# A change to a kernel

A Trainium2 kernel in Tile for eight cores. Each change is traced through the code before it is run; then its result is given, and at the end why.

## The inputs

From the reference program:

~~~python
D_MODEL = 1024
BATCH = 1
SEQ = 1024
DEPTH = 1
D_MIX = D_MODEL
D_SSM = D_MIX // 2
SSM_GROUP = 16
N_SSM_GROUPS = D_SSM // SSM_GROUP
SSM_STATE = 64
N_DIR = 2
D_FOURIER = D_MIX - D_SSM
N_FOURIER_HEADS = 4
FOURIER_HEAD_DIM = D_FOURIER // N_FOURIER_HEADS
D_FF = 2816
CONV_WIDTH = 3
RMS_EPS = 1e-6
DT_MIN = 1e-3
DT_MAX = 1e-1
kernel_name = "hymba_style_s5_fnet_convffn_encoder"
_drawn_inputs = setup_float32
def setup_float32(seed: int = 0) -> dict:
    key = jax.random.key(0)
    ks = jax.random.split(key, 24)
    f32 = jnp.float32
    G, P, H = N_SSM_GROUPS, SSM_STATE, SSM_GROUP
    def nrm(k, shape, scale):
        return jax.random.normal(k, shape, f32) * scale
    x = jax.random.normal(ks[0], (BATCH, SEQ, D_MODEL), f32)
    g_mix = 1.0 + nrm(ks[1], (DEPTH, D_MODEL), 0.02)
    w_in = nrm(ks[2], (DEPTH, D_MODEL, D_MIX), D_MODEL ** -0.5)
    ssm_lam_re = -0.5 * jnp.exp(nrm(ks[3], (DEPTH, N_DIR, G, P), 0.05))
    n_idx = jnp.arange(P, dtype=f32)
    ssm_lam_im = math.pi * n_idx + nrm(ks[4], (DEPTH, N_DIR, G, P), 0.01)
    ssm_log_dt = jax.random.uniform(ks[5], (DEPTH, N_DIR, G), f32,
                                    math.log(DT_MIN), math.log(DT_MAX))
    b_scale = (2.0 * H) ** -0.5
    ssm_b_re = nrm(ks[6], (DEPTH, N_DIR, G, P, H), b_scale)
    ssm_b_im = nrm(ks[7], (DEPTH, N_DIR, G, P, H), b_scale)
    c_scale = P ** -0.5
    ssm_c_re = nrm(ks[8], (DEPTH, N_DIR, G, H, P), c_scale)
    ssm_c_im = nrm(ks[9], (DEPTH, N_DIR, G, H, P), c_scale)
    ssm_d = nrm(ks[10], (DEPTH, D_SSM), 1.0)
    w_glu = nrm(ks[11], (DEPTH, D_SSM, D_SSM), D_SSM ** -0.5)
    b_glu = nrm(ks[12], (DEPTH, D_SSM), 0.02)
    w_fourier = nrm(ks[13], (DEPTH, N_FOURIER_HEADS, FOURIER_HEAD_DIM, FOURIER_HEAD_DIM),
                    FOURIER_HEAD_DIM ** -0.5)
    w_out = nrm(ks[14], (DEPTH, D_MIX, D_MODEL), D_MIX ** -0.5)
    g_ffn = 1.0 + nrm(ks[15], (DEPTH, D_MODEL), 0.02)
    w_up = nrm(ks[16], (DEPTH, D_MODEL, 2 * D_FF), D_MODEL ** -0.5)
    conv_w = nrm(ks[17], (DEPTH, CONV_WIDTH, 2 * D_FF), CONV_WIDTH ** -0.5)
    conv_b = nrm(ks[18], (DEPTH, 2 * D_FF), 0.02)
    w_down = nrm(ks[19], (DEPTH, D_FF, D_MODEL), D_FF ** -0.5)
    g_final = 1.0 + nrm(ks[20], (D_MODEL,), 0.02)
    return {
        "x": x, "g_mix": g_mix, "w_in": w_in,
        "ssm_lam_re": ssm_lam_re, "ssm_lam_im": ssm_lam_im, "ssm_log_dt": ssm_log_dt,
        "ssm_b_re": ssm_b_re, "ssm_b_im": ssm_b_im, "ssm_c_re": ssm_c_re, "ssm_c_im": ssm_c_im,
        "ssm_d": ssm_d, "w_glu": w_glu, "b_glu": b_glu, "w_fourier": w_fourier,
        "w_out": w_out, "g_ffn": g_ffn, "w_up": w_up, "conv_w": conv_w, "conv_b": conv_b,
        "w_down": w_down, "g_final": g_final,
    }
def setup_float32(seed=0):
    import zlib
    import numpy as np
    out = dict(_drawn_inputs(seed))
    spreads = {}
    factors = {'g_mix': 4.707,
     'ssm_lam_re': 8.0,
     'b_glu': 8.0,
     'g_ffn': 4.033,
     'conv_b': 4.046,
     'g_final': 2.95}
    for name, (base, spread) in spreads.items():
        noise = np.random.default_rng([zlib.crc32(name.encode()), seed]).standard_normal(out[name].shape)
        drawn = base * np.exp(spread * noise) if base else spread * noise
        out[name] = __import__('jax').numpy.asarray(drawn.astype(out[name].dtype))
    for name, factor in factors.items():
        out[name] = (out[name] * factor).astype(out[name].dtype)
    return out
def setup_inputs():
    return {k: jnp.asarray(v).astype(jnp.bfloat16) for k, v in setup_float32(0).items()}
~~~

## The kernel

This version passes the check below. Parts that the changes do not touch are left out, as marked.

~~~python
import math
import ml_dtypes
import numpy as np
import concourse.bass as bass
from concourse import mybir
from concourse.libnrt import get_dma_mask_from_physical
from concourse.replica_groups import PhysicalAddress, logical_to_physical_core_id
AF = mybir.ActivationFunctionType
ALU = mybir.AluOpType
BF = mybir.dt.bfloat16
F32 = mybir.dt.float32
ALL = ("core_a", "core_b", "hbm")
GROUPS = [list(range(8))]
TWO_PI = 2.0 * math.pi
NFF = 11
NPRE = 5
NOWN = 4
NDN = 4
EPS = 1e-6
MAGIC = 12582912.0
TURN = 2.0 * math.pi * (1 - 1e-6)
C_ID, C_CC, C_SC, C_IOTA, C_ALT = 0, 128, 256, 384, 512
C_END = 514
def input_shard_spec():
    return {
        "ssm_lam_re": (None, None, ALL, None),
        "ssm_lam_im": (None, None, ALL, None),
        "ssm_log_dt": (None, None, ALL),
        "ssm_b_re": (None, None, ALL, None, None),
        "ssm_b_im": (None, None, ALL, None, None),
        "ssm_c_re": (None, None, ALL, None, None),
        "ssm_c_im": (None, None, ALL, None, None),
        "ssm_d": (None, ALL),
        "w_fourier": (None, ("core_a", "core_b"), None, "hbm"),
    }
# ... lines 36 to 48 left out
    cs = np.concatenate([np.cos(ang), np.sin(ang)], 2) / 32
# ... lines 50 to 54 left out
def _route(arm, rank):
    base = arm.logical - arm.logical % 8
    dst = logical_to_physical_core_id(base + rank)
    return PhysicalAddress.from_phys(dst), get_dma_mask_from_physical(arm.pa.phys, dst)
def kernel(tc, ins, outs):
    nc = tc.nc
    V, S, G, T = nc.vector, nc.scalar, nc.gpsimd, nc.tensor
    out = outs[0]
    c_np, cs_np, ed_np = _constants()
    cst_d = nc.inline_tensor(c_np, "cst")
    cs_d = nc.inline_tensor(cs_np, "cstab")
    ed_d = nc.inline_tensor(ed_np, "edge")
    pid = nc.sync.partition_id()
    x_d = ins["x"]
    with tc.sbuf_pool(name="wp", bufs=1) as wp, tc.psum_pool(name="ps", bufs=8) as pp:
        def ps(shape, dt=F32):
            return pp.tile(shape, dt, tag="b", name="b")
        sp = wp
        def sb(shape, dt, name, pool=None):
            return (pool or sp).tile(shape, dt, name=name, tag=name)
        wup = [sb([128, 2, 1408], BF, f"wup{k}", wp) for k in range(8)]
        wout = sb([128, 8, 1024], BF, "wout", wp)
        wglu = sb([128, 4, 512], BF, "wglu", wp)
        cst = sb([128, C_END], BF, "cst_sb", wp)
        gfin = sb([128, 1024], BF, "gfin", wp)
        vec = sb([128, 96], F32, "vec", wp)
        bgh = sb([128, 4], F32, "bgh", wp)
        xown = sb([128, 1024], BF, "xown", wp)
        xh = sb([128, 1024], BF, "xh", wp)
        hsel = sb([128, 130], BF, "hsel", wp)
        zz = sb([64, 8, 130], BF, "zz", wp)
        yf = sb([64, 8, 130], BF, "yf", wp)
        zP = sb([128, 4, 130], BF, "zP", wp)
        fP = sb([128, 4, 130], BF, "fP", wp)
        hid = sb([128, 128], BF, "hid", wp)
        zg = sb([128, 4, 130], BF, "zg", wp)
        gt = sb([128, 4, 130], BF, "gt", wp)
        ones = sb([128, 128], BF, "ones", wp)
        hT = sb([128, 8, 130], BF, "hT", wp)
        hg = sb([128, 8, 130], BF, "hg", wp)
        hn = sb([128, 8, 130], BF, "hn", wp)
        hp = sb([128, 8, 130], BF, "hp", wp)
        sq = sb([128, 8, 130], BF, "sq", wp)
        mhalf = sb([128, 8], F32, "mhalf", wp)
        dum = sb([128, 2], F32, "dum", wp)
        ident = cst[:, C_ID : C_ID + 128]
        with tc.sbuf_pool(name="fp", bufs=1) as fp:
            sp = fp
            xr = sb([128, 8, 1024], BF, "xr")
            xT = sb([128, 8, 8, 128], BF, "xT")
            ET = mybir.EngineType
# ... lines 106 to 118 left out
                in_=ins["ssm_lam_im"][0].rearrange("d g p -> g d p"),
            )
            S.activation(dum[:, 0:1], dum[:, 1:2], AF.Exp)
            nc.sync.dma_start(out=cst[:], in_=cst_d[:, :])
            win = sb([128, 8, 192], BF, "win")
            w_in = ins["w_in"][0].rearrange("(k p) c -> p k c", p=128)
            wf = sb([128, 64], BF, "wf")
            gmx = sb([128, 8], BF, "gmx")
            G.dma_start(out=wf[:], in_=ins["w_fourier"][0, 0])
            nc.sync.dma_start(out=win[:, :, 64:192], in_=w_in[:, :, bass.ds((pid // 2) * 128 + 512, 128)])
            G.dma_start(out=gmx[:], in_=ins["g_mix"][0].rearrange("(k p) -> p k", p=128))
            bst = sb([128, 2, 4, 16], BF, "bst")
            for ri, nm in enumerate(("ssm_b_re", "ssm_b_im")):
                for d in range(2):
                    G.dma_start(
                        out=bst[64 * d : 64 * d + 64, ri],
                        in_=ins[nm][0, d].rearrange("g p h -> p g h"),
                    )
            cstg = sb([64, 2, 2, 64], BF, "cstg")
            for ri, nm in enumerate(("ssm_c_re", "ssm_c_im")):
                S.dma_start(
                    out=cstg[:, ri], in_=ins[nm][0].rearrange("d g h p -> (g h) d p")
                )
            xv = x_d[0].rearrange("(c j) d -> c j d", j=8)
            for j in range(8):
                nc.sync.dma_start(out=xr[:, j, :], in_=xv[:, j, :])
                if j == 1:
                    nc.sync.dma_start(out=win[:, :, 0:64], in_=w_in[:, :, bass.ds(pid * 64, 64)])
            dcol = sb([128, 4], BF, "dcol")
            dc1 = sb([16, 4], BF, "dc1")
            G.dma_start(out=dc1[:], in_=ins["ssm_d"][0].rearrange("(g h) -> h g", h=16))
            cs = sb([128, 8, 1024], BF, "cs")
            vB = sb([128, 128], BF, "vB")
            half = pid % 2
            cw_rows = ins["conv_w"][0].rearrange("k c -> (k c)")
            cw_rows = cw_rows.rearrange("(q s t p) -> s q t p", s=2, t=11, p=128)
            cb_rows = ins["conv_b"][0].rearrange("(q s t p) -> s q t p", s=2, t=11, p=128)
            bgl = sb([128, 4], BF, "bgl")
            V.memset(xh[:], 0.0)
            V.memset(hsel[:], 0.0)
            small = [
                (bgl[:], ins["b_glu"][0].rearrange("(p m) -> p m", m=4)),
                (hsel[0:2, :].unsqueeze(1), ed_d[:, bass.ds(pid, 1), :]),
                (xh[0:1, :], x_d[0, bass.ds((pid * 128 + 1023) % 1024, 1), :]),
                (xh[1:2, :], x_d[0, bass.ds((pid * 128 + 128) % 1024, 1), :]),
            ]
            for q in range(6):
                small.append((vB[11 * q : 11 * q + 11, :], cw_rows[bass.ds(half, 1), q].rearrange("s t p -> (s t) p")))
            for q in range(2):
                small.append(
                    (vB[66 + 11 * q : 77 + 11 * q, :], cb_rows[bass.ds(half, 1), q].rearrange("s t p -> (s t) p"))
                )
            small.append((vB[88:96, :], ins["g_ffn"][0].rearrange("(t p) -> t p", p=128)))
            def load_small(n):
                for _ in range(n):
                    o, i = small.pop(0)
                    nc.sync.dma_start(out=o, in_=i)
            for h in range(2):
                nc.sync.dma_start(out=cs[:, 4 * h : 4 * h + 4], in_=cs_d[:, 4 * h : 4 * h + 4, :])
                load_small(3)
            nc.sync.dma_start(out=wglu[:], in_=ins["w_glu"][0].rearrange("(p k) c -> p k c", k=4))
            load_small(1)
            wo = ins["w_out"][0].rearrange("(h p k) c -> h p k c", h=2, k=4)
            for h in (1, 0):
                nc.sync.dma_start(out=wout[:, 4 * h : 4 * h + 4], in_=wo[h])
                load_small(3)
            nc.sync.dma_start(out=xown[:], in_=x_d[0, bass.ds(pid * 128, 128), :])
            nc.sync.dma_start(out=gfin[:], in_=ins["g_final"].rearrange("(o d) -> o d", o=1).to_broadcast([128, 1024]))
            wu = ins["w_up"][0].rearrange("(k p) (b s c) -> s k p b c", p=128, b=2, s=2)
            wd = ins["w_down"][0].rearrange("(s t p) c -> s t p c", s=2, p=128)
            def load_up(k):
                for b in range(2):
                    nc.sync.dma_start(
                        out=wup[k][:, b, :], in_=wu[bass.ds(half, 1), k, :, b, :].rearrange("s p c -> (s p) c")
                    )
            for k in range(NPRE):
                load_up(k)
            V.memset(ones[:], 1.0)
            V.memset(zz[:, 0, 0:1], 0.0)
            V.memset(zz[:, 7, 129:130], 0.0)
            V.memset(yf[:, 0, 0:1], 0.0)
            V.memset(yf[:, 7, 129:130], 0.0)
            V.memset(mhalf[:], -0.5)
            X = sb([128, 2, 4, 128], BF, "X")
            V.memset(X[0:64, :, :, 0:1], 0.0)
            V.memset(X[64:128, :, :, 127:128], 0.0)
            bpad = sb([128, 2, 4, 240], BF, "bpad")
            CW = sb([128, 2, 4, 17, 16], BF, "CW")
            V.memset(bpad[:], 0.0)
            V.memset(CW[0:64, :, :, 0:8, :], 0.0)
            V.memset(CW[64:128, :, :, 9:17, :], 0.0)
            NQ = 9
            Wc = sb([128, 8, 192], BF, "Wc")
            ss = sb([128, 8], F32, "ss")
            rinv = sb([128, 8], F32, "rinv")
            utok = gt[:].rearrange("p a b -> p (a b)")[:, 0:512].rearrange("p (g j h) -> p g j h", g=4, j=8)
            pq = sb([128, 8, 128], BF, "pq")
            junk = sq[:].rearrange("p a b -> p (a b)")[:, 0:1024]
            tps, pjs = {}, {}
            def x_transpose(j):
                tps[j] = ps([128, 8, 128], BF)
                for k in range(8):
                    T.transpose(tps[j][:, k, :], xr[:, j, 128 * k : 128 * k + 128], ident)
            def x_square(j):
                S.activation(junk, xr[:, j, :], AF.Square, accum_out=ss[:, j : j + 1])
            def x_evict(j):
                V.tensor_copy(xT[:, j], tps[j][:])
            def rstd(h):
                s_ = slice(4 * h, 4 * h + 4)
                G.tensor_scalar(rinv[:, s_], ss[:, s_], 1.0 / 1024, EPS, ALU.mult, ALU.add)
                G.tensor_tensor(rinv[:, s_], rinv[:, s_], mhalf[:, 0:4], ALU.pow)
            def project(jp):
                pjs[jp] = ps([128, 2, 192])
                for jj in range(2):
                    for k in range(8):
                        T.matmul(
                            pjs[jp][:, jj, :], xT[:, 2 * jp + jj, k, :], Wc[:, k, :], start=k == 0, stop=k == 7
                        )
            def evict_u(jp):
                V.tensor_mul(
                    utok[:, :, 2 * jp : 2 * jp + 2, :].rearrange("c g j h -> c j g h"),
                    pjs[jp][:, :, 0:64].rearrange("c j (g h) -> c j g h", h=16),
                    rinv[:, 2 * jp : 2 * jp + 2].unsqueeze(2).unsqueeze(3).to_broadcast([128, 2, 4, 16]),
                )
            def evict_v(jp):
                for jj in range(2):
                    j = 2 * jp + jj
                    S.activation(pq[:, j, :], pjs[jp][:, jj, 64:192], AF.Identity, scale=rinv[:, j : j + 1])
            V.tensor_copy(
                pst[64:68, :].rearrange("g (d p) -> g d p", d=2),
                ld4[64:68, :].unsqueeze(2).to_broadcast([4, 2, 64]),
            )
            pps = ps([128, 128], BF)
            T.transpose(pps[:], pst[:], ident)
            prm = sb([128, 3, 4], F32, "prm")
            V.tensor_copy(prm[:], pps[:, 0:96].rearrange("p (k c) -> p k c", k=3)[:, :, 0:4])
# ... lines 255 to 260 left out
            den = sb([128, 4], F32, "den")
            V.tensor_mul(ab[:], lam, dt[:].unsqueeze(1).to_broadcast([128, 2, 4]))
            V.tensor_add(den[:], lsq[:, 0], lsq[:, 1])
            qio = cst[:, C_IOTA : C_IOTA + NQ].unsqueeze(2).to_broadcast([128, NQ, 4])
            aq = sb([128, NQ, 4], F32, "aq")
            V.tensor_scalar_mul(ab[:, 1, :], ab[:, 1, :], 1.0 / TWO_PI)
            V.tensor_mul(aq[:], qio, ab[:, 0, :].unsqueeze(1).to_broadcast([128, NQ, 4]))
            eq = sb([128, NQ, 4], F32, "eq")
            S.activation(eq[:], aq[:], AF.Exp)
            th = sb([128, 2, NQ, 4], F32, "th")
            rd = sb([128, 2, NQ, 4], F32, "rd")
            V.tensor_mul(th[:, 1], qio, ab[:, 1, :].unsqueeze(1).to_broadcast([128, NQ, 4]))
            V.reciprocal(den[:], den[:])
            V.tensor_scalar_add(th[:, 0], th[:, 1], 0.25)
            li = sb([128, 2, 4], F32, "li")
            V.tensor_mul(li[:], lam, den[:].unsqueeze(1).to_broadcast([128, 2, 4]))
            V.tensor_scalar(rd[:], th[:], MAGIC, MAGIC, ALU.add, ALU.subtract)
            V.tensor_sub(th[:], th[:], rd[:])
            sc = sb([128, 2, NQ, 4], F32, "sc")
            S.activation(sc[:], th[:], AF.Sin, scale=TURN)
            rot = sb([128, 2, 4, 128], F32, "rot")
            kk = sb([128, 2, 4, 128], F32, "kk")
            cio = cst[:, C_IOTA : C_IOTA + 128].unsqueeze(1).to_broadcast([128, 4, 128])
            V.tensor_mul(rot[:, 1], cio, th[:, 1, 8, :].unsqueeze(2).to_broadcast([128, 4, 128]))
            rdec = sb([128, 4, 128], F32, "rdec")
            G.tensor_copy(rdec[:], eq[:, 8, :].unsqueeze(2).to_broadcast([128, 4, 128]))
            G.memset(rdec[:, :, 0:1], 0.0)
            G.tensor_scalar_add(rot[:, 0], rot[:, 1], 0.25)
            G.tensor_scalar(kk[:, 0], rot[:, 0], MAGIC, MAGIC, ALU.add, ALU.subtract)
            G.tensor_sub(rot[:, 0], rot[:, 0], kk[:, 0])
            ab_ps = ps([128, 128])
            T.matmul(ab_ps[:, 0:64], cst[:, C_CC : C_CC + 128], wf[:], start=True, stop=True)
            T.matmul(ab_ps[:, 64:128], cst[:, C_SC : C_SC + 128], wf[:], start=True, stop=True)
            AB = sb([128, 128], BF, "AB")
            V.tensor_copy(AB[:], ab_ps[:])
            wt_ps = ps([128, 8, 128], BF)
            for k in range(8):
                T.transpose(wt_ps[:, k, :], win[:, k, 64:192], ident)
            WvT = sb([128, 8, 128], BF, "WvT")
            V.tensor_copy(WvT[:], wt_ps[:])
            x_transpose(0)
            x_square(0)
            gm = gmx[:].unsqueeze(2)
            wv_ps = [ps([128, 4, 128]) for _ in range(2)]
            for k in range(8):
                T.matmul(wv_ps[k // 4][:, k % 4, :], WvT[:, k, :], AB[:], start=True, stop=True)
            x_evict(0)
            V.tensor_mul(Wc[:, :, 0:64], win[:, :, 0:64], gm.to_broadcast([128, 8, 64]))
            for h in range(2):
                V.tensor_mul(
                    Wc[:, 4 * h : 4 * h + 4, 64:192], wv_ps[h][:],
                    gm[:, 4 * h : 4 * h + 4].to_broadcast([128, 4, 128]),
                )
            x_transpose(1)
            x_square(1)
            x_evict(1)
            pw = sb([128, 2, NQ, 4], F32, "pw")
            V.tensor_mul(pw[:], sc[:], eq[:].unsqueeze(1).to_broadcast([128, 2, NQ, 4]))
            nn = sb([128, 2, 4], F32, "nn")
            V.tensor_scalar_add(nn[:, 0], pw[:, 0, 1], -1.0)
            V.tensor_copy(nn[:, 1], pw[:, 1, 1])
            pwb = sb([128, 2, 8, 4], F32, "pwb")
            V.tensor_copy(pwb[0:64], pw[0:64, :, 7::-1, :])
            V.tensor_copy(pwb[64:128], pw[64:128, :, 0:8, :])
            x_transpose(2)
            x_square(2)
            x_evict(2)
            project(0)
            q1 = sb([128, 2, 4], F32, "q1")
            q2 = sb([128, 2, 4], F32, "q2")
            V.tensor_mul(q1[:], nn[:], li[:, 0].unsqueeze(1).to_broadcast([128, 2, 4]))
            V.tensor_mul(q2[:], nn[:], li[:, 1].unsqueeze(1).to_broadcast([128, 2, 4]))
            qq = sb([128, 2, 4], F32, "qq")
            V.tensor_add(qq[:, 0], q1[:, 0], q2[:, 1])
            V.tensor_sub(qq[:, 1], q1[:, 1], q2[:, 0])
            x_transpose(3)
            x_square(3)
            x_evict(3)
            b1 = sb([128, 2, 4, 16], F32, "b1")
            b2 = sb([128, 2, 4, 16], F32, "b2")
            BSH = [128, 2, 4, 16]
            V.tensor_mul(b1[:], bst[:], qq[:, 0].unsqueeze(2).unsqueeze(1).to_broadcast(BSH))
            V.tensor_mul(b2[:], bst[:], qq[:, 1].unsqueeze(2).unsqueeze(1).to_broadcast(BSH))
            bb = sb([128, 2, 4, 16], F32, "bb")
            V.tensor_sub(bb[:, 0], b1[:, 0], b2[:, 1])
            V.tensor_add(bb[:, 1], b1[:, 1], b2[:, 0])
            V.tensor_copy(bpad[:, 0, :, 112:128], bb[:, 0])
            V.tensor_scalar_mul(bpad[:, 1, :, 112:128], bb[:, 1], -1.0)
            rstd(0)
            x_transpose(4)
            x_square(4)
            x_evict(4)
            project(1)
            BL = sb([128, 2, 4, 128], BF, "BL")
            m1 = sb([128, 2, 4, 144], BF, "m1")
            m2 = sb([128, 2, 4, 144], BF, "m2")
            SH = [128, 4, 8, 16]
            def bc_b(ri):
                return bb[:, ri].unsqueeze(2).to_broadcast(SH)
            def bc_p(ri):
                return pwb[:, ri].rearrange("p j g -> p g j").unsqueeze(3).to_broadcast(SH)
            def v4(m):
                return m[:, :, 0:128].rearrange("p g (j h) -> p g j h", h=16)
            G.tensor_mul(v4(m2[:, 0]), bc_b(1), bc_p(1))
            G.tensor_mul(v4(m2[:, 1]), bc_b(1), bc_p(0))
            V.tensor_mul(v4(m1[:, 0]), bc_b(0), bc_p(0))
            x_transpose(5)
            x_square(5)
            evict_v(0)
            x_evict(5)
            V.tensor_mul(v4(m1[:, 1]), bc_b(0), bc_p(1))
            evict_u(0)
            V.tensor_scalar(kk[:, 1], rot[:, 1], MAGIC, MAGIC, ALU.add, ALU.subtract)
            x_transpose(6)
            x_square(6)
            x_evict(6)
            V.tensor_sub(rot[:, 1], rot[:, 1], kk[:, 1])
            project(2)
            x_transpose(7)
            x_square(7)
            rstd(1)
            x_evict(7)
            evict_u(1)
            V.tensor_sub(BL[:, 0], m1[:, 0, :, 0:128], m2[:, 0, :, 0:128])
            V.tensor_add(BL[:, 1], m1[:, 1, :, 0:128], m2[:, 1, :, 0:128])
            rt = sb([128, 2, 4, 128], BF, "rt")
            S.activation(rt[:], rot[:], AF.Sin, scale=TURN)
            evict_v(1)
            project(3)
            bt_ps = ps([128, 2, 4, 128], BF)
            for ri in range(2):
                for g in range(4):
                    T.transpose(bt_ps[:, ri, g, :], BL[:, ri, g, :], ident)
            BT = sb([128, 2, 4, 128], BF, "BT")
            S.copy(BT[:], bt_ps[:])
            c_ps = ps([128, 2, 64], BF)
            for ri in range(2):
                T.transpose(
                    c_ps[:, ri, :], cstg[:, ri].rearrange("q d p -> q (d p)"), cst[0:64, C_ID : C_ID + 64]
                )
            cc = sb([128, 2, 4, 16], F32, "cc")
# ... lines 402 to 404 left out
            evict_v(2)
            evict_v(3)
            S.activation(dum[:, 0:1], rt[:, 0, 0, 0:1], AF.Gelu_apprx_tanh)
            u_ps = ps([128, 4, 128], BF)
            for g in range(4):
                T.transpose(u_ps[:, g, :], utok[:, g].rearrange("c j h -> c (j h)"), ident)
            U = sb([128, 4, 128], BF, "U")
            CO = sb([128, 2, 4, 8, 16], BF, "CO")
            SQ = [128, 4, NQ, 16]
            def bc_c(ri):
                return cc[:, ri].unsqueeze(2).to_broadcast(SQ)
            def bc_q(ri):
                return pw[:, ri].rearrange("p q g -> p g q").unsqueeze(3).to_broadcast(SQ)
            def v9(m):
                return m.rearrange("p g (j h) -> p g j h", h=16)
            G.tensor_mul(v9(m2[:, 0]), bc_c(1), bc_q(1))
            G.tensor_mul(v9(m2[:, 1]), bc_c(1), bc_q(0))
            V.tensor_mul(v9(m1[:, 0]), bc_c(0), bc_q(0))
            V.tensor_copy(U[:], u_ps[:])
            V.tensor_mul(v9(m1[:, 1]), bc_c(0), bc_q(1))
            e_ps = [ps([128, 4, 128]) for _ in range(2)]
            E = sb([128, 2, 4, 128], BF, "E")
            for ri in range(2):
                for g in range(4):
                    T.matmul(e_ps[ri][0:64, g, :], BT[:, ri, g, 0:64], U[:, g, :], start=True, stop=True)
                    T.matmul(e_ps[ri][64:128, g, :], BT[:, ri, g, 64:128], U[:, g, ::-1], start=True, stop=True)
                S.copy(E[:, ri], e_ps[ri][:])
            for ri in range(2):
                o = ALU.subtract if ri == 0 else ALU.add
                V.tensor_tensor(CW[0:64, ri, :, 8:17, :], v9(m1[:, ri])[0:64], v9(m2[:, ri])[0:64], o)
                V.tensor_tensor(CW[64:128, ri, :, 8::-1, :], v9(m1[:, ri])[64:128], v9(m2[:, ri])[64:128], o)
            dsl = zP[0:16, 0, 0:128].rearrange("p (j h) -> p j h", h=16)
            G.tensor_scalar_mul(hid[:], ident, 0.5)
            G.tensor_copy(dsl, cst[0:16, C_ID : C_ID + 16].unsqueeze(1).to_broadcast([16, 8, 16]))
            d_ps = ps([128, 4])
            T.matmul(d_ps[:], zP[0:16, 0, 0:128], dc1[:], start=True, stop=True)
            S.copy(dcol[:], d_ps[:])
            dk = zg[:].rearrange("p a b -> p (a b)")[:, 0:512].rearrange("p (g c) -> p g c", g=4)
            cosT, sinT = rt[:, 0], rt[:, 1]
            t1 = [sb([128, 4, 128], BF, f"t1{i}") for i in range(4)]
            G.tensor_mul(t1[3][:], E[:, 1], cosT)
            G.tensor_mul(
                dk, ident.unsqueeze(1).to_broadcast([128, 4, 128]), dcol[:].unsqueeze(2).to_broadcast([128, 4, 128])
            )
            S.copy(CO[0:64], CW[0:64, :, :, 9:17, :])
            S.copy(CO[64:128], CW[64:128, :, :, 0:8, :])
            k_ps = ps([128, 4, 128])
            for g in range(4):
                for n in range(16):
                    j, ri = n // 2, n % 2
                    T.matmul(
                        k_ps[:, g, :],
                        bpad[:, ri, g, 112 - 16 * j : 240 - 16 * j],
                        CW[:, ri, g, 8 - j : 16 - j, :].rearrange("p q h -> p (q h)"),
                        start=n == 0,
                        stop=False,
                    )
                T.matmul(k_ps[:, g, :], ident, dk[:, g, :], start=False, stop=True)
            KM = sb([128, 4, 128], BF, "KM")
            S.copy(KM[:], k_ps[:])
            V.tensor_mul(t1[0][:], E[:, 0], cosT)
            V.tensor_mul(t1[2][:], E[:, 0], sinT)
            V.tensor_mul(t1[1][:], E[:, 1], sinT)
            zin = sb([128, 2, 4, 128], BF, "zin")
            Z = sb([128, 2, 4, 128], BF, "Z")
            def scan(ri):
                V.tensor_tensor_scan(
                    Z[:, ri].rearrange("p g c -> p (g c)"),
                    rdec[:].rearrange("p g c -> p (g c)"),
                    zin[:, ri].rearrange("p g c -> p (g c)"),
                    0.0,
                    ALU.mult,
                    ALU.add,
                )
            w1 = [sb([128, 4, 128], BF, f"t1{i}") for i in range(4)]
# ... lines 480 to 485 left out
            V.tensor_mul(w1[1][:], Z[:, 1], sinT)
            V.tensor_mul(w1[2][:], Z[:, 1], cosT)
            for ri in range(2):
                a, b = w1[2 * ri], w1[2 * ri + 1]
                op = ALU.add if ri == 0 else ALU.subtract
                V.tensor_tensor(X[0:64, ri, :, 1:128], a[0:64, :, 0:127], b[0:64, :, 0:127], op)
                V.tensor_tensor(
                    X[64:128, ri, :, 0:127], a[64:128, :, 126::-1], b[64:128, :, 126::-1], op
                )
            ep = ps([64, 512])
            op_ = ps([64, 512])
            e5 = ps([64, 8])
            for j in range(8):
                T.matmul(ep[:], pq[:, j, 0:64], cs[:, j, 0:512], start=j == 0, stop=j == 7)
                T.matmul(
                    e5[:, 0:1], pq[:, j, 0:64], cst[:, C_ALT + j % 2 : C_ALT + j % 2 + 1], start=j == 0, stop=j == 7
                )
            for j in range(8):
                T.matmul(op_[:], pq[:, j, 64:128], cs[:, j, 512:1024], start=j == 0, stop=j == 7)
            es = hT[0:64].rearrange("p a b -> p (a b)")[:, 0:513]
            os_ = hg[0:64].rearrange("p a b -> p (a b)")[:, 0:513]
            S.copy(es[:, 0:512], ep[:])
            S.copy(es[:, 512:513], e5[:, 0:1])
            S.copy(os_[:, 0:512], op_[:])
            G.memset(os_[:, 512:513], 0.0)
            V.tensor_sub(
                yf[:, 0:4, 1:129],
                es[:, 0:512].rearrange("p (r i) -> p r i", i=128),
                os_[:, 0:512].rearrange("p (r i) -> p r i", i=128),
            )
            for r in range(4):
                hi = 512 - 128 * r
                V.tensor_add(yf[:, 4 + r, 1:129], es[:, hi : hi - 128 : -1], os_[:, hi : hi - 128 : -1])
            V.tensor_copy(yf[:, 1:8, 0:1], yf[:, 0:7, 128:129])
            V.tensor_copy(yf[:, 0:7, 129:130], yf[:, 1:8, 1:2])
            y_ps = ps([128, 4, 128])
            for g in range(4):
                T.matmul(y_ps[:, g, :], U[:, g, :], KM[:, g, :], start=True, stop=False)
                for ri in range(2):
                    T.matmul(
                        y_ps[:, g, :],
                        X[:, ri, g, :],
                        CO[:, ri, g].rearrange("p j h -> p (j h)"),
                        start=False,
                        stop=ri == 1,
                    )
# ... lines 532 to 536 left out
            )
            z_ps = [ps([64, 4, 128]) for _ in range(2)]
            for j in (0, 7, 1, 2, 3, 4, 5, 6):
                T.matmul(
                    z_ps[j // 4][:, j % 4, :], Zt[:, j].rearrange("c g h -> c (g h)"), hid[:], start=True, stop=True
                )
            zo = zz[:, :, 1:129].rearrange("p r (c j) -> p r c j", j=8)
            S.copy(zz[:, 1:8, 0:1], z_ps[1][:, 3, 15:127:16].unsqueeze(2))
            S.copy(zz[:, 0:7, 129:130], z_ps[0][:, 0, 16:128:16].unsqueeze(2))
            V.tensor_copy(zo[:, :, :, 0:4], z_ps[0][:].rearrange("p j (r c) -> p r c j", c=16))
            S.copy(zo[:, :, :, 4:8], z_ps[1][:].rearrange("p j (r c) -> p r c j", c=16))
            man.__exit__(None, None, None)
            vps = ps([128, 96], BF)
            T.transpose(vps[:], vB[0:96, :], cst[0:96, C_ID : C_ID + 96])
            V.tensor_copy(vec[:], vps[:])
            S.mul(bgh[:], bgl[:], 0.5)
            with tc.collective(replica_groups=GROUPS, shared_outs=[fP[:], zP[:]], sems=2) as cc:
                for n, (dst, src) in enumerate(((fP, yf), (zP, zz))):
                    inc = cc.remote_dma_broadcast_einops(
                        dst[:], src[:], remote_sem=cc.sems[n], rearrange="R (P Q) S F -> S (R P) Q F",
                        sizes={"Q": 4},
                    )
                    cc.wait_inc(cc.sems[n], inc.ins.remote_sem_inc() if hasattr(inc, "ins") else inc, acquire=[dst[:]])
            for k in range(NPRE, 8):
                G.tensor_copy(wup[k][0:1, :, 0:1], zz[0:1, 0:2, 1:2])
                load_up(k)
        with tc.sbuf_pool(name="lp", bufs=1, reuse_waits="tile") as lp:
            wdn = []
            def load_dn(t):
                if t >= NDN:
                    G.tensor_copy(wdn[t][0:1, 0:1], hn[0:1, 7, 0:1])
                nc.sync.dma_start(out=wdn[t][:], in_=wd[bass.ds(half, 1), t].rearrange("s p c -> (s p) c"))
            for t in range(NFF):
                wdn.append(sb([128, 1024], BF, f"wdn{t}", lp))
# ... lines 571 to 573 left out
            ga1 = sb([128, 8, 257], F32, "ga1", lp)
            hb = [ps([128, 3, 130]) for _ in range(3)]
            def hps(m):
                return hb[m // 3][:, m % 3, :]
            for m in range(8):
                T.matmul(
                    hps(m), xh[:, 128 * m : 128 * m + 128], hsel[:], start=m % 3 == 0, stop=False,
                    skip_group_check=True,
                )
                T.matmul(
                    hps(m)[:, 1:129], xown[:, 128 * m : 128 * m + 128], ident, start=False, stop=False,
                    skip_group_check=True,
                )
            for k in range(4):
                for m in range(8):
                    T.matmul(
                        hps(m), wout[:, 4 + k, 128 * m : 128 * m + 128], fP[:, k, :], start=False, stop=False,
                        skip_group_check=True,
                    )
            for m in range(4):
                g_ps = ps([128, 130])
                for k in range(4):
                    T.matmul(g_ps[:], wglu[:, k, m:512:4], zP[:, k, :], start=k == 0, stop=k == 3)
                S.activation(gt[:, m, :], g_ps[:], AF.Tanh, bias=bgh[:, m : m + 1], scale=1.0)
                V.scalar_tensor_tensor(zg[:, m], gt[:, m], 1.0, zP[:, m], ALU.add, ALU.mult)
            for m in range(8):
                for k in range(4):
                    T.matmul(
                        hps(m), wout[:, k, 128 * m : 128 * m + 128], zg[:, k, :], start=False, stop=k == 3,
                        skip_group_check=True,
                    )
# ... lines 605 to 632 left out
            def to_peer(cc, dst, src):
                for arm in tc.SwitchCoreId([mybir.EngineType.Pool], n=128):
                    pa, mask = _route(arm, (arm.logical % 8) ^ 1)
                    cc.remote_dma(
                        dst, src, remote_sem=cc.sems[0], pid=pa.pnc, routing_id=pa.rid, dma_engine_mask=mask
                    )
                cc.wait_inc(cc.sems[0], 16, acquire=[dst])
# ... lines 640 to 651 left out
            def up(i, src, own):
# ... lines 653 to 659 left out
                cv = op.tile([128, 2, 128], F32, tag="cv", name="cv", bufs=3)
                ga = op.tile([128, 128], F32, tag="ga", name="ga", bufs=3)
                if own:
                    hh = op.tile([128, 128], BF, name=f"ho{i}")
                else:
                    hh = op.tile([128, 128], BF, tag="hh", name="hh", bufs=4)
# ... lines 666 to 680 left out
            def down(i, hh, o, h, first, last):
                T.matmul(
                    o[:], hh[:], wdn[i][:, 512 * h : 512 * h + 512], start=first, stop=last, skip_group_check=True
                )
            ho, hq = {}, {}
            def down_peer(i):
                for h in range(2):
                    down(i, hq[i], o_ps[2 + h], h, i == 0, i == NFF - 1)
# ... lines 689 to 709 left out
            og0 = op.tile([128, 512], BF, name="og0")
            og1 = op.tile([128, 512], F32, name="og1")
            fs = op.tile([128, 2], F32, name="fs")
            jf = op.tile([128, 512], BF, name="jf")
# ... lines 714 to 728 left out
            ms = op.tile([128, 1], F32, name="ms")
            of1 = op.tile([128, 257], F32, name="of1")
# ... lines 731 to 750 left out
                        def finish_rows(q, a, b):
                            rows = slice(128 * q, 128 * q + 128)
                            nc.sync.dma_start(out=out[0, rows, 512:1024], in_=b[:, 0:256].bitcast(BF))
                            V.tensor_scalar_mul(a, a, b[:, 256:257])
                            nc.sync.dma_start(out=out[0, rows, 0:512], in_=a)
# ... lines 756 to 762 left out
~~~

## The check

Each version is built for the chip and then run in the instruction-level simulator with its race detector on. The run must end, and the outputs must be finite and agree with the reference within bounds. A version can fail by a data race, a semaphore race, a deadlock, NaN or inf, wrong values, a read of memory that it has not written, or a refusal by the build. The simulator fills memory that was never written with NaN and refuses most reads of bytes that still belong to an earlier tile. Tile gives a tile its slot at its first write; tiles of one tag take their slots in the order in which the code first writes them, while other ready work may be reordered; a deadlock over slots is found when the kernel is built.

## Change 1, to the kernel above

~~~diff
--- before.py
+++ after.py
@@ -125,7 +125,6 @@
             wf = sb([128, 64], BF, "wf")
             gmx = sb([128, 8], BF, "gmx")
             G.dma_start(out=wf[:], in_=ins["w_fourier"][0, 0])
-            nc.sync.dma_start(out=win[:, :, 64:192], in_=w_in[:, :, bass.ds((pid // 2) * 128 + 512, 128)])
             G.dma_start(out=gmx[:], in_=ins["g_mix"][0].rearrange("(k p) -> p k", p=128))
             bst = sb([128, 2, 4, 16], BF, "bst")
             for ri, nm in enumerate(("ssm_b_re", "ssm_b_im")):
@@ -143,10 +142,20 @@
             for j in range(8):
                 nc.sync.dma_start(out=xr[:, j, :], in_=xv[:, j, :])
                 if j == 1:
+                    nc.sync.dma_start(out=win[:, :, 64:192], in_=w_in[:, :, bass.ds((pid // 2) * 128 + 512, 128)])
+                if j == 2:
                     nc.sync.dma_start(out=win[:, :, 0:64], in_=w_in[:, :, bass.ds(pid * 64, 64)])
-            dcol = sb([128, 4], BF, "dcol")
             dc1 = sb([16, 4], BF, "dc1")
+            sh = sb([16, 240], BF, "sh")
+            V.memset(sh[:], 0.0)
             G.dma_start(out=dc1[:], in_=ins["ssm_d"][0].rearrange("(g h) -> h g", h=16))
+            dk16 = sb([16, 4, 16], BF, "dk16")
+            G.tensor_copy(sh[:, 112:128], cst[0:16, C_ID : C_ID + 16])
+            G.tensor_scalar_mul(hid[:], ident, 0.5)
+            G.tensor_mul(
+                dk16[:], cst[0:16, C_ID : C_ID + 16].unsqueeze(1).to_broadcast([16, 4, 16]),
+                dc1[:].unsqueeze(2).to_broadcast([16, 4, 16]),
+            )
             cs = sb([128, 8, 1024], BF, "cs")
             vB = sb([128, 128], BF, "vB")
             half = pid % 2
@@ -202,9 +211,8 @@
             X = sb([128, 2, 4, 128], BF, "X")
             V.memset(X[0:64, :, :, 0:1], 0.0)
             V.memset(X[64:128, :, :, 127:128], 0.0)
-            bpad = sb([128, 2, 4, 240], BF, "bpad")
+            bb16 = sb([128, 2, 4, 16], BF, "bb16")
             CW = sb([128, 2, 4, 17, 16], BF, "CW")
-            V.memset(bpad[:], 0.0)
             V.memset(CW[0:64, :, :, 0:8, :], 0.0)
             V.memset(CW[64:128, :, :, 9:17, :], 0.0)
             NQ = 9
@@ -285,9 +293,10 @@
             rdec = sb([128, 4, 128], F32, "rdec")
             G.tensor_copy(rdec[:], eq[:, 8, :].unsqueeze(2).to_broadcast([128, 4, 128]))
             G.memset(rdec[:, :, 0:1], 0.0)
-            G.tensor_scalar_add(rot[:, 0], rot[:, 1], 0.25)
-            G.tensor_scalar(kk[:, 0], rot[:, 0], MAGIC, MAGIC, ALU.add, ALU.subtract)
-            G.tensor_sub(rot[:, 0], rot[:, 0], kk[:, 0])
+            for j in range(2):
+                x_transpose(j)
+                x_square(j)
+                x_evict(j)
             ab_ps = ps([128, 128])
             T.matmul(ab_ps[:, 0:64], cst[:, C_CC : C_CC + 128], wf[:], start=True, stop=True)
             T.matmul(ab_ps[:, 64:128], cst[:, C_SC : C_SC + 128], wf[:], start=True, stop=True)
@@ -298,22 +307,19 @@
                 T.transpose(wt_ps[:, k, :], win[:, k, 64:192], ident)
             WvT = sb([128, 8, 128], BF, "WvT")
             V.tensor_copy(WvT[:], wt_ps[:])
-            x_transpose(0)
-            x_square(0)
             gm = gmx[:].unsqueeze(2)
             wv_ps = [ps([128, 4, 128]) for _ in range(2)]
             for k in range(8):
                 T.matmul(wv_ps[k // 4][:, k % 4, :], WvT[:, k, :], AB[:], start=True, stop=True)
-            x_evict(0)
-            V.tensor_mul(Wc[:, :, 0:64], win[:, :, 0:64], gm.to_broadcast([128, 8, 64]))
+            G.tensor_mul(Wc[:, :, 0:64], win[:, :, 0:64], gm.to_broadcast([128, 8, 64]))
             for h in range(2):
                 V.tensor_mul(
                     Wc[:, 4 * h : 4 * h + 4, 64:192], wv_ps[h][:],
                     gm[:, 4 * h : 4 * h + 4].to_broadcast([128, 4, 128]),
                 )
-            x_transpose(1)
-            x_square(1)
-            x_evict(1)
+            G.tensor_scalar_add(rot[:, 0], rot[:, 1], 0.25)
+            G.tensor_scalar(kk[:, 0], rot[:, 0], MAGIC, MAGIC, ALU.add, ALU.subtract)
+            G.tensor_sub(rot[:, 0], rot[:, 0], kk[:, 0])
             pw = sb([128, 2, NQ, 4], F32, "pw")
             V.tensor_mul(pw[:], sc[:], eq[:].unsqueeze(1).to_broadcast([128, 2, NQ, 4]))
             nn = sb([128, 2, 4], F32, "nn")
@@ -344,16 +350,16 @@
             bb = sb([128, 2, 4, 16], F32, "bb")
             V.tensor_sub(bb[:, 0], b1[:, 0], b2[:, 1])
             V.tensor_add(bb[:, 1], b1[:, 1], b2[:, 0])
-            V.tensor_copy(bpad[:, 0, :, 112:128], bb[:, 0])
-            V.tensor_scalar_mul(bpad[:, 1, :, 112:128], bb[:, 1], -1.0)
+            V.tensor_copy(bb16[:, 0], bb[:, 0])
+            V.tensor_scalar_mul(bb16[:, 1], bb[:, 1], -1.0)
             rstd(0)
             x_transpose(4)
             x_square(4)
             x_evict(4)
             project(1)
             BL = sb([128, 2, 4, 128], BF, "BL")
-            m1 = sb([128, 2, 4, 144], BF, "m1")
-            m2 = sb([128, 2, 4, 144], BF, "m2")
+            m1 = sb([128, 2, 4, 128], BF, "m1")
+            m2 = sb([128, 2, 4, 128], BF, "m2")
             SH = [128, 4, 8, 16]
             def bc_b(ri):
                 return bb[:, ri].unsqueeze(2).to_broadcast(SH)
@@ -411,17 +417,19 @@
             U = sb([128, 4, 128], BF, "U")
             CO = sb([128, 2, 4, 8, 16], BF, "CO")
             SQ = [128, 4, NQ, 16]
+            m1c = sb([128, 2, 4, 144], BF, "m1c")
+            m2c = sb([128, 2, 4, 144], BF, "m2c")
             def bc_c(ri):
                 return cc[:, ri].unsqueeze(2).to_broadcast(SQ)
             def bc_q(ri):
                 return pw[:, ri].rearrange("p q g -> p g q").unsqueeze(3).to_broadcast(SQ)
             def v9(m):
                 return m.rearrange("p g (j h) -> p g j h", h=16)
-            G.tensor_mul(v9(m2[:, 0]), bc_c(1), bc_q(1))
-            G.tensor_mul(v9(m2[:, 1]), bc_c(1), bc_q(0))
-            V.tensor_mul(v9(m1[:, 0]), bc_c(0), bc_q(0))
+            G.tensor_mul(v9(m2c[:, 0]), bc_c(1), bc_q(1))
+            G.tensor_mul(v9(m2c[:, 1]), bc_c(1), bc_q(0))
+            V.tensor_mul(v9(m1c[:, 0]), bc_c(0), bc_q(0))
             V.tensor_copy(U[:], u_ps[:])
-            V.tensor_mul(v9(m1[:, 1]), bc_c(0), bc_q(1))
+            V.tensor_mul(v9(m1c[:, 1]), bc_c(0), bc_q(1))
             e_ps = [ps([128, 4, 128]) for _ in range(2)]
             E = sb([128, 2, 4, 128], BF, "E")
             for ri in range(2):
@@ -431,35 +439,45 @@
                 S.copy(E[:, ri], e_ps[ri][:])
             for ri in range(2):
                 o = ALU.subtract if ri == 0 else ALU.add
-                V.tensor_tensor(CW[0:64, ri, :, 8:17, :], v9(m1[:, ri])[0:64], v9(m2[:, ri])[0:64], o)
-                V.tensor_tensor(CW[64:128, ri, :, 8::-1, :], v9(m1[:, ri])[64:128], v9(m2[:, ri])[64:128], o)
-            dsl = zP[0:16, 0, 0:128].rearrange("p (j h) -> p j h", h=16)
-            G.tensor_scalar_mul(hid[:], ident, 0.5)
-            G.tensor_copy(dsl, cst[0:16, C_ID : C_ID + 16].unsqueeze(1).to_broadcast([16, 8, 16]))
-            d_ps = ps([128, 4])
-            T.matmul(d_ps[:], zP[0:16, 0, 0:128], dc1[:], start=True, stop=True)
-            S.copy(dcol[:], d_ps[:])
-            dk = zg[:].rearrange("p a b -> p (a b)")[:, 0:512].rearrange("p (g c) -> p g c", g=4)
+                V.tensor_tensor(CW[0:64, ri, :, 8:17, :], v9(m1c[:, ri])[0:64], v9(m2c[:, ri])[0:64], o)
+                V.tensor_tensor(CW[64:128, ri, :, 8::-1, :], v9(m1c[:, ri])[64:128], v9(m2c[:, ri])[64:128], o)
             cosT, sinT = rt[:, 0], rt[:, 1]
             t1 = [sb([128, 4, 128], BF, f"t1{i}") for i in range(4)]
             G.tensor_mul(t1[3][:], E[:, 1], cosT)
-            G.tensor_mul(
-                dk, ident.unsqueeze(1).to_broadcast([128, 4, 128]), dcol[:].unsqueeze(2).to_broadcast([128, 4, 128])
-            )
+            ep = ps([64, 512])
+            op_ = ps([64, 512])
+            e5 = ps([64, 8])
+            for j in range(8):
+                T.matmul(ep[:], pq[:, j, 0:64], cs[:, j, 0:512], start=j == 0, stop=j == 7)
+                T.matmul(
+                    e5[:, 0:1], pq[:, j, 0:64], cst[:, C_ALT + j % 2 : C_ALT + j % 2 + 1], start=j == 0, stop=j == 7
+                )
+            for j in range(8):
+                T.matmul(op_[:], pq[:, j, 64:128], cs[:, j, 512:1024], start=j == 0, stop=j == 7)
+            TT = sb([16, 4, 240], BF, "TT")
+            tt_ps = [ps([16, 2, 240]) for _ in range(2)]
+            for g in range(4):
+                tp = tt_ps[g // 2][:, g % 2, :]
+                for ri in range(2):
+                    T.matmul(
+                        tp, bb16[:, ri, g, :], CW[:, ri, g, 1:16, :].rearrange("p q h -> p (q h)"),
+                        start=ri == 0, stop=False,
+                    )
+                T.matmul(tp[:, 112:128], cst[0:16, C_ID : C_ID + 16], dk16[:, g, :], start=False, stop=True)
+            es = hT[0:64].rearrange("p a b -> p (a b)")[:, 0:513]
+            os_ = hg[0:64].rearrange("p a b -> p (a b)")[:, 0:513]
+            S.copy(es[:, 0:512], ep[:])
+            S.copy(es[:, 512:513], e5[:, 0:1])
+            S.copy(TT[:, 0:2], tt_ps[0][:])
+            S.copy(TT[:, 2:4], tt_ps[1][:])
+            k_ps = ps([128, 4, 128])
+            for j in range(8):
+                a = 16 * (7 - j)
+                T.matmul(k_ps[:], sh[:, a : a + 128], TT[:, :, a : a + 128], start=j == 0, stop=j == 7)
             S.copy(CO[0:64], CW[0:64, :, :, 9:17, :])
             S.copy(CO[64:128], CW[64:128, :, :, 0:8, :])
-            k_ps = ps([128, 4, 128])
-            for g in range(4):
-                for n in range(16):
-                    j, ri = n // 2, n % 2
-                    T.matmul(
-                        k_ps[:, g, :],
-                        bpad[:, ri, g, 112 - 16 * j : 240 - 16 * j],
-                        CW[:, ri, g, 8 - j : 16 - j, :].rearrange("p q h -> p (q h)"),
-                        start=n == 0,
-                        stop=False,
-                    )
-                T.matmul(k_ps[:, g, :], ident, dk[:, g, :], start=False, stop=True)
+            S.copy(os_[:, 0:512], op_[:])
+            G.memset(os_[:, 512:513], 0.0)
             KM = sb([128, 4, 128], BF, "KM")
             S.copy(KM[:], k_ps[:])
             V.tensor_mul(t1[0][:], E[:, 0], cosT)
@@ -492,22 +510,6 @@
                 V.tensor_tensor(
                     X[64:128, ri, :, 0:127], a[64:128, :, 126::-1], b[64:128, :, 126::-1], op
                 )
-            ep = ps([64, 512])
-            op_ = ps([64, 512])
-            e5 = ps([64, 8])
-            for j in range(8):
-                T.matmul(ep[:], pq[:, j, 0:64], cs[:, j, 0:512], start=j == 0, stop=j == 7)
-                T.matmul(
-                    e5[:, 0:1], pq[:, j, 0:64], cst[:, C_ALT + j % 2 : C_ALT + j % 2 + 1], start=j == 0, stop=j == 7
-                )
-            for j in range(8):
-                T.matmul(op_[:], pq[:, j, 64:128], cs[:, j, 512:1024], start=j == 0, stop=j == 7)
-            es = hT[0:64].rearrange("p a b -> p (a b)")[:, 0:513]
-            os_ = hg[0:64].rearrange("p a b -> p (a b)")[:, 0:513]
-            S.copy(es[:, 0:512], ep[:])
-            S.copy(es[:, 512:513], e5[:, 0:1])
-            S.copy(os_[:, 0:512], op_[:])
-            G.memset(os_[:, 512:513], 0.0)
             V.tensor_sub(
                 yf[:, 0:4, 1:129],
                 es[:, 0:512].rearrange("p (r i) -> p r i", i=128),
@@ -545,11 +547,11 @@
             S.copy(zz[:, 0:7, 129:130], z_ps[0][:, 0, 16:128:16].unsqueeze(2))
             V.tensor_copy(zo[:, :, :, 0:4], z_ps[0][:].rearrange("p j (r c) -> p r c j", c=16))
             S.copy(zo[:, :, :, 4:8], z_ps[1][:].rearrange("p j (r c) -> p r c j", c=16))
+            S.mul(bgh[:], bgl[:], 0.5)
             man.__exit__(None, None, None)
             vps = ps([128, 96], BF)
             T.transpose(vps[:], vB[0:96, :], cst[0:96, C_ID : C_ID + 96])
             V.tensor_copy(vec[:], vps[:])
-            S.mul(bgh[:], bgl[:], 0.5)
             with tc.collective(replica_groups=GROUPS, shared_outs=[fP[:], zP[:]], sems=2) as cc:
                 for n, (dst, src) in enumerate(((fP, yf), (zP, zz))):
                     inc = cc.remote_dma_broadcast_einops(
~~~

### Trace

**Step 1, inventory of the hunks.**
1. The load of `win[:, :, 64:192]` leaves its early place.
2. It is reissued on sync after `xr[1]`, and `win[:, :, 0:64]` follows `xr[2]`. `dcol` goes. `sh` [16, 240] and `dk16` [16, 4, 16] are new, and `hid` is written early on GpSimd.
3. `bpad` is replaced by `bb16` [128, 2, 4, 16].
4. The GpSimd `rot[:, 0]` chain leaves. Transposes, squares and evictions of j = 0 and 1 move before `ab_ps`.
5. The old places of those two go, `Wc[:, :, 0:64]` moves to GpSimd, and the `rot` chain reappears.
6. `bb16` is filled; `m1` and `m2` shrink to 128 columns.
7. `m1c` and `m2c` (144 columns) are new for the C products.
8. `d_ps`, `dsl` in `zP` and `dk` in `zg` go. `ep`, `op_` and `e5` move up. `tt_ps`, `TT` and a new `k_ps` loop appear, and the `es`/`os_` copies move up.
9. The old Fourier block goes.
10. `S.mul(bgh...)` moves before `man.__exit__`.

**Step 2, the moved loads.** Does any reader of `win` come before its writer? `T.transpose(wt_ps[:, k, :], win[:, k, 64:192], ident)` and the `Wc` product come well after the j loop in code order. Both DMAs write disjoint columns of `win`, and Tile tracks the read after write. Neither DMA waits on compute. Closed by that code order.

**Step 3, `sh`, `dk16`, `hid`.** `V.memset(sh[:], 0.0)` writes all 240 columns; `G.tensor_copy(sh[:, 112:128], cst[0:16, ...])` then overwrites 16. The two engines meet on one tile, a dependency that Tile records. `cst` was loaded on sync earlier. `dk16` reads `dc1`, whose DMA is issued just above it. All operands are in SBUF, so GpSimd's lack of a PSUM port does not matter. The shapes are [16, 4, 16] against two broadcasts of the same shape. `hid` keeps the value 0.5·I, and its printed reader is the `z_ps` matmul.

**Step 4, early transposes and PSUM slots.** Tag "b" has eight slots. First writes now run `pps`, `tps[0]`, `tps[1]`, `ab_ps`, `wt_ps`, `wv_ps` ×2, `tps[2]`, then `pjs[0]`. The ninth takes a slot after `pps`, whose `prm` copy is far behind. `tps[0]` and `tps[1]` are read by `x_evict` before `ab_ps` in code order. Can an evictor depend on something later? `x_evict(0)` needs only the transposes of `xr[0]`, so no cycle forms.

**Step 5, `rot` and `Wc`.** The chain `G.tensor_scalar_add(rot[:, 0], rot[:, 1], 0.25)` must read `rot[:, 1]` before `V.tensor_sub(rot[:, 1], rot[:, 1], kk[:, 1])`. That subtraction still stands after `x_evict(6)`, so a tracked write after read holds it. `Wc[:, :, 0:64]` on GpSimd reads `win` and `gmx`, both SBUF. `project(0)` comes later and reads `Wc`, a tracked dependency.

**Step 6, `m1`/`m2`.** `v4` slices `m[:, :, 0:128]` and the `BL` operations read 0:128, all inside 128 columns. `v9` splits 144 columns into 9×16 and is now applied only to `m1c`/`m2c`, whose rows are 144. Each half is written before the `CW` operations read it.

**Step 7, the algebra of `k_ps`.** In the old code, at block j `bpad[..., 112-16j:240-16j]` is nonzero at output rows 16j to 16j+15, multiplying `CW` index 8-j+q for q = 0..7. In the new code `TT` holds indices 1 to 15 (15×16 = 240 columns), index i at column 16(i-1).
- j = 0: a = 112. `sh[:, 112:240]` has the identity at rows 0..15; `TT` columns 112..239 are indices 8..15. Match.
- j = 3: a = 64. The identity falls at rows 48..63; columns 64..191 are indices 5..12. Match.
- j = 7: a = 0. Rows 112..127; columns 0..127 are indices 1..8. Match.

The D term adds `dk16` at `tp[:, 112:128]`, index 8. It lands at columns 112-a = 16j of row block j, the diagonal. Old `dcol` at row (j, h) was `dc1[h, g]`, so the value is the same. `TT` is rounded to bf16 once, and the identity pass then carries it exactly into `KM`; the old path also rounded once, at `KM`. The values agree up to accumulation order.

**Step 8, are the `CW` bytes written?** Indices 1..15 are read on all partitions. Lower half: 0:8 memset, 8:17 written. Upper half: 9:17 memset, `8::-1` writes 8 down to 0. Nothing is unwritten.

**Step 9, PSUM bits in `tt_ps`.** Each tile is 2×240×4 = 1920 bytes, one bank. For g = 0, ri = 0 sets the bits over 240 columns, ri = 1 adds, and the K=16 matmul adds on 16 columns where the bits are set. Then g = 1 starts and clears the bank's bits. Is a partial sum of g = 0 lost? The Trainium skill's PSUM page says `first_mm` clears bits, not data, and g = 0 has had its last matmul, so it survives. The K=16 operand starts at partition 0 and shares row group 0 with the K=128 ones, so they are not separate row tiles. The closing `stop=True` covers 16 of 240 columns without `skip_group_check`. The skill says `last_mm` has no effect on the chip; how the group check regards a narrower last matmul is not stated, so a small doubt stays.

**Step 10, the `k_ps` loop.** `TT[:, :, a : a + 128]` is 4×128 = 512 moving columns and `k_ps` is 2048 bytes, exactly one bank. Slots: `u_ps`, `e_ps` ×2, `ep`, `op_`, `e5`, `tt_ps` ×2, `k_ps`. The ninth follows `u_ps`, freed by `V.tensor_copy(U[:], u_ps[:])`. `op_` stays held until `S.copy(os_[:, 0:512], op_[:])`, which stands after the `k_ps` matmuls, but those need no slot from it. `y_ps` then follows the `e_ps` tiles, freed by `E`. No deadlock.

**Step 11, moved Fourier copies.** `pq` is complete after `evict_v(3)`, earlier in code. `es` and `os_` alias `hT` and `hg`; their printed readers are the `yf` operations, later. `os_[:, 512:513]` still gets its memset. Lines 480 to 485 and 532 to 536 are not printed, so nothing is claimed of them.

**Step 12, removed scratch in `zP` and `zg`.** The removed waits include `dsl`→`d_ps` and `dk`→`k_ps`. `zP` now has no local access before the collective, as `fP` has none; with no earlier access in the printed code, a peer's write has nothing to overrun. `zg` is wholly written per m by `scalar_tensor_tensor` before `wout` matmuls read it.

**Step 13, space, bytes per partition.** Added: 480+128+256+4608+1920 = 7392. Removed: 3840+512 and `dcol`, padded to 32. Growth is about 3008. Printed tiles: `wp` about 92800 and `fp` about 113600, so 206400 against about 208 KiB. Unprinted tiles have some 6.5 KB left; they look like about 2 KB at most. The total cannot be formed exactly, yet nothing shows an overflow.

**Step 14, `bgh`.** `bgl` comes from `load_small`; the move only changes position, and the `Tanh` reader is far later.

**Step 15, weighing.** No certain fault was found. The riskiest new access is the windowed read of `TT` by `k_ps`, closed by `a = 16 * (7 - j)` with the hand-run trips. The remaining doubts are the narrow closing matmul and the space left. The forecast is that the version passes.

Verdict before the run: it passes the check (chance of passing: 85 in 100).

### Result

The version passed the check.

## Why change 1 passed

A near version read memory that it had not written, or went out of bounds:

~~~text
concourse.bass_interp.WorkerFailure: Worker process crashed during simulation: 1 (exit code 1), 2 (exit code 1), 3 (exit code 1), 4 (exit code 1), 5 (exit code 1), 6 (exit code 1), 7 (exit code 1), 8 (exit code 1)
Worker 1 raised RuntimeError: Attempt to read data for sbuf tensor TT_597 (id: 100) accessed memory that's uninitialized
(The other workers' errors are in this exception's `raised`, and on stderr.)
~~~

From that version to this one:

~~~diff
--- before.py
+++ after.py
@@ -465,4 +465,10 @@
                     )
                 T.matmul(tp[:, 112:128], cst[0:16, C_ID : C_ID + 16], dk16[:, g, :], start=False, stop=True)
+            es = hT[0:64].rearrange("p a b -> p (a b)")[:, 0:513]
+            os_ = hg[0:64].rearrange("p a b -> p (a b)")[:, 0:513]
+            S.copy(es[:, 0:512], ep[:])
+            S.copy(es[:, 512:513], e5[:, 0:1])
+            S.copy(TT[:, 0:2], tt_ps[0][:])
+            S.copy(TT[:, 2:4], tt_ps[1][:])
             k_ps = ps([128, 4, 128])
             for j in range(8):
@@ -471,10 +477,4 @@
             S.copy(CO[0:64], CW[0:64, :, :, 9:17, :])
             S.copy(CO[64:128], CW[64:128, :, :, 0:8, :])
-            es = hT[0:64].rearrange("p a b -> p (a b)")[:, 0:513]
-            os_ = hg[0:64].rearrange("p a b -> p (a b)")[:, 0:513]
-            S.copy(es[:, 0:512], ep[:])
-            S.copy(es[:, 512:513], e5[:, 0:1])
-            S.copy(TT[:, 0:2], tt_ps[0][:])
-            S.copy(TT[:, 2:4], tt_ps[1][:])
             S.copy(os_[:, 0:512], op_[:])
             G.memset(os_[:, 512:513], 0.0)
~~~

The easiest place to break is the first read of `TT`, a new tile with no memset. The `k_ps` loop reads `TT[:, :, a : a + 128]` with `a = 16 * (7 - j)`. Its windows run from 112 to 240 at j = 0 down to 0 to 128 at j = 7, over all four g, so together they cover all 240 columns.

Two lines supply those bytes: `S.copy(TT[:, 0:2], tt_ps[0][:])` and `S.copy(TT[:, 2:4], tt_ps[1][:])`. In this version both stand before the loop, and together they fill [16, 4, 240].

In the near version the same copies stood after the loop and after the two `CO` copies. Tile derives dependencies from the order in which code accesses a tile. There the matmuls came first, so no write could be their producer and the copies became later overwrites. Every worker stopped, and worker 1's message names the tile: `sbuf tensor TT_597` with memory that is `uninitialized`.

The `es` copies moved in the same edit, but their printed readers, the `yf` operations, come later in both versions, so only the `TT` copies decide it. The rule that unwritten memory may as a rule not be read comes from the check and the message.

The trace in hindsight. The forecast was right, but no step quoted the two `S.copy(TT...)` lines as writers ahead of the loop. Step 7 proved which columns of `TT` are read. Step 15 picked that read as the riskiest, yet closed it with `a = 16 * (7 - j)`, which bounds the window (at most 112 + 128 = 240) and says nothing of initialisation. Step 8 made the written-before-read check, but for `CW`.

No step's conclusion is false. One detail of step 10 is: it lists `op_` before `e5`, but the code first writes `e5`, in the loop with `ep`, before `op_`. The count is unchanged, and `k_ps` is still the ninth.

Step 13 guessed the unprinted tiles at about 2 KB; its 7392 − 4384 = 3008 recounts correctly. The pass settles both open doubts for this build: the closing matmul over 16 of 240 columns is accepted, and the space suffices. Chip behaviour was not run.

To carry over. When a change inserts a staging tile between two matmul stages, such as `TT` between `tt_ps` and `k_ps`, check that the copies filling it stand earlier in the code than the loop reading it and cover every window. Tile does not move a later write ahead of an earlier read.
